# One decoder-layer step with retention, convolution, attention, feed-forward and gated input

A Trainium2 kernel in Tile, and a series of changes to it. Each change is traced through the code, then its result is given.

Weight panels of eight 128 by 128 blocks stream through `prep`, which loads one on the sync queue, rounds it into a float32r `hi` tile on ScalarE and puts the remainder into `lo` on VectorE. For each plane `mm` issues three products per 288-column half, and each half accumulates in its own bank of the eight-bank `psum` pool. The retention and attention branches are generators in `bg`: `unit` calls `pump` after its fourth and eighth planes, and `drain` finishes a branch before its results are used. `handover` finishes one normalization and starts the next by halves, so that TensorE keeps working while `stats` and `residual` run. Tile derives the waits between conflicting accesses to a tile from the order in which the code writes and reads it, and gives out pool slots by tag in the order of first writes.

## The inputs

The reference program's inputs, by name, type and shape:

~~~text
x_prompt: float32 [1, 512, 1024]
x_sample: float32 [8, 8, 1024]
p_prompt: float32 [1, 1, 512, 256]
p_sample: float32 [1, 8, 8, 256]
state_ret: float32 [1, 8, 4, 64, 128]
cache_win_k: float32 [1, 8, 128, 2, 64]
cache_win_v: float32 [1, 8, 128, 2, 64]
state_conv: float32 [1, 8, 2, 512]
g_mix_pre: float32 [1, 1024]
w_in: float32 [1, 1024, 6912]
conv_w: float32 [1, 3, 512]
attn_sinks: float32 [1, 8]
w_branch: float32 [1, 3, 512, 1024]
w_out: float32 [1, 1024, 1024]
g_mix_post: float32 [1, 1024]
g_ffn_pre: float32 [1, 1024]
w_ff1: float32 [1, 1024, 4096]
w_ff2: float32 [1, 4096, 1024]
g_ffn_post: float32 [1, 1024]
g_ple: float32 [1, 1024]
w_ple_gate: float32 [1, 1024, 1024]
w_ple_proj: float32 [1, 256, 1024]
~~~

## The kernel

This version passes the check below.

~~~python
from contextlib import ExitStack
import concourse.bass as bass
import concourse.tile as tile
from concourse import bass_utils, mybir
from concourse._compat import with_exitstack
F32 = mybir.dt.float32
F32R = mybir.dt.float32r
AF = mybir.ActivationFunctionType
ALU = mybir.AluOpType
AX = mybir.AxisListType
P = 128
T = 576
H = 288
NP = 512
EPS = 1e-6
SLOPES = [2.0 ** (-(h + 1)) for h in range(8)]
C_IDENT, C_DMASK, C_QDEC, C_KDEC, C_CDEC, C_DMS, C_QDS, C_KDS, C_DIST, C_ATTS, C_END = (
    0, 128, 640, 1152, 1156, 1158, 1414, 1446, 1478, 1734, 2118)
S_G, S_CW, S_SC, S_SINK, S_SINKS, S_END = 0, 40, 52, 116, 124, 125
def panels():
    out = []
    def cols(name, ms):
        for m in ms:
            out.append([(name, k, m) for k in range(8)])
    cols("rq", range(2))
    cols("rk", range(2))
    cols("rv", range(4))
    cols("rg", range(4))
    for t in range(4):
        cols("cc", [t])
        cols("ch", [t])
        cols("cb", [t])
    for n in ("conv", "ret", "att"):
        if n == "ret":
            cols("ak", [0])
            cols("av", [0])
            cols("aq", range(4))
        for mp in range(4):
            cols("g" + n, [2 * mp])
            out.append([("b" + n, k, m) for m in (2 * mp, 2 * mp + 1) for k in range(4)])
            cols("g" + n, [2 * mp + 1])
    cols("wo", range(8))
    out.append([("pp", k, m) for m in range(4) for k in range(2)])
    for c in range(4):
        cols("f1", range(8 * c, 8 * c + 8))
        out.extend([[("f2", 8 * c + k, m) for k in range(8)] for m in range(8)])
    out.append([("pp", k, m) for m in range(4, 8) for k in range(2)])
    cols("pg", range(8))
    return out
@with_exitstack
def decoder_step(ctx: ExitStack, tc: tile.TileContext, xT, pT, W, consts, smalls, s0q, s0t, ckT, cv,
                 yT, o_rp, o_rs, o_akT, o_avT, o_ck, o_cv, o_conv):
    nc = tc.nc
    V, A, G, PE = nc.vector, nc.scalar, nc.gpsimd, nc.tensor
    cpool = ctx.enter_context(tc.tile_pool(name="cpool", bufs=1))
    big = ctx.enter_context(tc.tile_pool(name="big", bufs=14))
    wst = ctx.enter_context(tc.tile_pool(name="wst", bufs=2))
    whi = ctx.enter_context(tc.tile_pool(name="whi", bufs=3))
    wlo = ctx.enter_context(tc.tile_pool(name="wlo", bufs=3))
    tmp = ctx.enter_context(tc.tile_pool(name="tmp", bufs=5))
    hlf = ctx.enter_context(tc.tile_pool(name="hlf", bufs=3))
    bgt = ctx.enter_context(tc.tile_pool(name="bgt", bufs=5))
    sml = ctx.enter_context(tc.tile_pool(name="sml", bufs=4))
    psum = ctx.enter_context(tc.tile_pool(name="psum", bufs=8, space=bass.MemoryType.PSUM))
    uid = [0]
    def nm(s):
        uid[0] += 1
        return f"{s}{uid[0]}"
    def bigt(dt=F32, s="big"):
        return big.tile([P, 4, T], dt, tag="big", name=nm(s))
    def tmpt(dt=F32):
        return tmp.tile([P, T], dt, tag="tmp", name=nm("tmp"))
    def bgtile(dt=F32):
        return bgt.tile([P, 512], dt, tag="bgt", name=nm("bgt"))
    def bank(s="ps"):
        return psum.tile([P, 512], F32, tag="ps", name=nm(s))
    def halft():
        return hlf.tile([P, H], F32, tag="hlf", name=nm("hlf"))
    class Act8:
        def __init__(self, dt=F32, s="a8", n=2):
            self.t = [bigt(dt, s) for _ in range(n)]
        def __call__(self, k):
            return self.t[k // 4][:, k % 4, :]
    plan = panels()
    wprep = {}
    def prep(j, pieces=1):
        if j >= len(plan) or j in wprep:
            return
        st = wst.tile([P, 8, P], F32, tag="wst", name=nm("wst"))
        hi = whi.tile([P, 8, P], F32R, tag="whi", name=nm("whi"))
        lo = wlo.tile([P, 8, P], F32R, tag="wlo", name=nm("wlo"))
        wprep[j] = (hi, lo)
        n = 8 // pieces
        for q in range(pieces):
            c = slice(n * q, n * q + n)
            nc.sync.dma_start(out=st[:, c, :].rearrange("p k m -> p (k m)"), in_=W[j][:, n * P * q:n * P * q + n * P])
            A.copy(out=hi[:, c, :], in_=st[:, c, :])
            V.tensor_tensor(out=lo[:, c, :], in0=st[:, c, :], in1=hi[:, c, :].bitcast(F32), op=ALU.subtract)
            yield
    pos = [0]
    def need(j):
        for _ in prep(j):
            pass
    def nextw(ahead=2):
        j = pos[0]
        for q in range(j, j + ahead + 1):
            need(q)
        pos[0] += 1
        return wprep.pop(j)
    bg = []
    def pump(n=1):
        for _ in range(n):
            while bg:
                try:
                    next(bg[0])
                    break
                except StopIteration:
                    bg.pop(0)
    def drain():
        while bg:
            pump()
    HS = (slice(0, H), slice(H, T))
    def mm(w, kw, ps, xh, xl, first, last):
        hi, lo = w
        for lhs, rhs, s, e in ((hi, xh, first, False), (hi, xl, False, False), (lo, xh, False, last)):
            for i, p in enumerate(ps):
                if p is not None:
                    PE.matmul(p[:, :H], lhsT=lhs[:, kw, :], rhs=rhs[:, HS[i]], start=s, stop=e)
    def unit(w, xh, xl, kws, ks, half=None):
        ps = [bank("pm") if half in (None, i) else None for i in range(2)]
        n = len(ks)
        for q in range(n):
            mm(w, kws[q], ps, xh(ks[q]), xl(ks[q]), q == 0, q == n - 1)
            if q % 4 == 3:
                pump()
        return ps
    def kgroup(ws, xh, xl, half=None):
        ps = [[bank("pm") if half in (None, i) else None for i in range(2)] for _ in ws]
        for k in range(8):
            for w, p in zip(ws, ps):
                mm(w, k, p, xh(k), xl(k), k == 0, k == 7)
        return ps
    sm = cpool.tile([P, S_END], F32, name="sm")
    A.dma_start(out=sm, in_=smalls)
    X = Act8(F32, "x")
    cst = cpool.tile([P, C_END], F32, name="cst")
    ident = cst[:, C_IDENT:C_IDENT + P]
    ones_d = cpool.tile([P, P], F32, name="ones_d")
    V.memset(ones_d, 1.0 / 1024.0)
    ones_h = cpool.tile([P, P], F32, name="ones_h")
    V.memset(ones_h, 1.0 / 128.0)
    mhalf = cpool.tile([P, 18], F32, name="mhalf")
    V.memset(mhalf, -0.5)
    def gain(i, k):
        return sm[:, S_G + 8 * i + k:S_G + 8 * i + k + 1]
    def rsqrt(v, w, out, c=1.0):
        nb = w // 32
        t1 = tmpt()
        V.transpose(t1[:, :w], v)
        tv = t1[:, :w].rearrange("p (b q) -> p b q", q=32)
        a = sml.tile([P, 18], F32, tag="rs_a", name=nm("rs_a"))
        b = sml.tile([P, 18], F32, tag="rs_b", name=nm("rs_b"))
        d = sml.tile([P, 18], F32, tag="rs_d", name=nm("rs_d"))
        a, b, d = a[:, :nb], b[:, :nb], d[:, :nb]
        V.tensor_scalar(a, tv[:, :, 0], EPS, None, op0=ALU.add)
        G.tensor_tensor(out=b, in0=a, in1=mhalf[:, :nb], op=ALU.pow)
        V.scalar_tensor_tensor(d, b, -0.5 * c, b, op0=ALU.mult, op1=ALU.mult)
        V.tensor_tensor(out=d, in0=d, in1=a, op=ALU.mult)
        t2 = tmpt()
        t2v = t2[:, :w].rearrange("p (b q) -> p b q", q=32)
        V.scalar_tensor_tensor(t2v, d.unsqueeze(2).to_broadcast([P, nb, 32]), 1.5 * c,
                               b.unsqueeze(2).to_broadcast([P, nb, 32]), op0=ALU.add, op1=ALU.mult)
        V.transpose(out, t2[:, :w])
    def stats(sq_sum, rb, i):
        p = bank("pb")
        PE.matmul(p[:, :H], lhsT=ones_d, rhs=sq_sum[:, HS[i]], start=True, stop=True)
        rsqrt(p[:, :H], H, rb[:, HS[i]])
    def sqsum(src, k, acc):
        if k == 0:
            A.activation(acc, src, AF.Square)
        else:
            s = tmpt()
            A.activation(s, src, AF.Square)
            V.tensor_tensor(out=acc, in0=acc, in1=s, op=ALU.add)
    def split_gain(src, gi, k, hi, lo):
        A.activation(hi, src, AF.Copy, scale=gain(gi, k))
        V.scalar_tensor_tensor(lo, src, gain(gi, k), hi.bitcast(F32), op0=ALU.mult, op1=ALU.subtract)
    def split(src, hi, lo):
        A.copy(out=hi, in_=src)
        V.tensor_tensor(out=lo, in0=src, in1=hi.bitcast(F32), op=ALU.subtract)
    def times_r(out, ps, r):
        for i in range(2):
            V.tensor_tensor(out=out[:, HS[i]], in0=ps[i][:, :H], in1=r[:, HS[i]], op=ALU.mult)
    XH, XL = Act8(F32R, "xh"), Act8(F32R, "xl")
    ss = cpool.tile([P, T], F32, tag="ss", name="ss1")
    rb = cpool.tile([P, T], F32, tag="rb", name="rb1")
    for k in range(8):
        A.dma_start(out=X(k), in_=xT[:, k, :])
    first = [prep(0, 4), prep(1, 4)]
    for k in range(8):
        if k % 2 == 0:
            for f in first:
                next(f)
        split_gain(X(k), 0, k, XH(k), XL(k))
    nc.sync.dma_start(out=cst, in_=consts)
    ps_first = kgroup([wprep.pop(0), wprep.pop(1)], XH, XL)
    pos[0] = 2
    for k in range(8):
        sqsum(X(k), k, ss)
    ident_k = list(range(8))
    ps_first.append(unit(nextw(), XH, XL, ident_k, ident_k))
    for i in range(2):
        stats(ss, rb, i)
    def z_unit():
        if ps_first:
            return ps_first.pop(0)
        return unit(nextw(), XH, XL, ident_k, ident_k)
    rq = bigt(F32, "rq")
    rk = bigt(F32, "rk")
    rv = bigt(F32, "rv")
    rg = bigt(F32, "rg")
    G.memset(rq, 0.0)
    for t in range(2):
        ps = z_unit()
        for hh in range(2):
            r = slice(64 * hh, 64 * hh + 64)
            for i in range(2):
                V.tensor_tensor(out=rq[r, 2 * t + hh, HS[i]], in0=ps[i][r, :H], in1=rb[r, HS[i]], op=ALU.mult)
    for t in range(2):
        times_r(rk[:, t, :], z_unit(), rb)
    for t in range(4):
        times_r(rv[:, t, :], z_unit(), rb)
    for t in range(4):
        z = tmpt()
        times_r(z, z_unit(), rb)
        th = tmpt()
        A.activation(th, z, AF.Tanh, scale=0.5)
        V.scalar_tensor_tensor(rg[:, t, :], th, 1.0, z, op0=ALU.add, op1=ALU.mult)
    RH, RL = bigt(F32R, "rh"), bigt(F32R, "rl")
    def ret_out(po, w, c0):
        ov = po[:, :4 * w]
        sq = bgtile()
        A.activation(sq[:, :4 * w], ov, AF.Square)
        yield
        pn = bank("pb")
        PE.matmul(pn[:, :4 * w], lhsT=ones_h, rhs=sq[:, :4 * w], start=True, stop=True)
        rs = bgtile()
        rsqrt(pn[:, :4 * w], 4 * w, rs[:, :4 * w], 0.5)
        t1 = bgtile()
        t1v = t1[:, :4 * w].rearrange("p (h i) -> p h i", h=4)
        V.tensor_tensor(out=t1v, in0=ov.rearrange("p (h i) -> p h i", h=4), in1=rg[:, :, c0:c0 + w], op=ALU.mult)
        V.tensor_tensor(out=t1[:, :4 * w], in0=t1[:, :4 * w], in1=rs[:, :4 * w], op=ALU.mult)
        split(t1v, RH[:, :, c0:c0 + w], RL[:, :, c0:c0 + w])
    def hrow(h):
        return slice(64 * (h % 2), 64 * (h % 2) + 64)
    def ret_gen():
        vt = big.tile([P, 4, T], F32, tag="big", name="vt")
        state = None
        for c in range(4):
            cs = slice(128 * c, 128 * c + 128)
            pv = bank("pb")
            for h in range(4):
                PE.transpose(pv[:, 128 * h:128 * h + 128], rv[:, h, cs], ident)
            vc = vt[:, c, :512]
            A.copy(out=vc, in_=pv)
            pst = bank("pb")
            for h in range(4):
                PE.matmul(pst[:, 128 * h:128 * h + 128], lhsT=rk[:, h // 2, cs], rhs=rq[:, h, cs],
                          start=True, stop=True)
            st = bgtile()
            V.tensor_tensor(out=st, in0=pst, in1=cst[:, C_DMASK:C_DMASK + 512], op=ALU.mult)
            pk = bank("pb")
            for hp in range(2):
                PE.transpose(pk[:, 128 * hp:128 * hp + 128], rk[:, hp, cs], ident)
            kd = bgtile()
            V.tensor_tensor(out=kd[:, :256].rearrange("p (h d) -> p h d", h=4),
                            in0=pk[:, :256].rearrange("p (h d) -> p h d", h=4),
                            in1=cst[:, C_KDEC:C_KDEC + 4].unsqueeze(2).to_broadcast([P, 4, 64]), op=ALU.mult)
            if c:
                qd = bgtile().rearrange("p (h i) -> p h i", h=4)
                V.tensor_tensor(out=qd, in0=rq[:, :, cs],
                                in1=cst[:, C_QDEC:C_QDEC + 512].rearrange("p (h i) -> p h i", h=4), op=ALU.mult)
            yield
            po = bank("pb")
            for h in range(4):
                o = po[:, 128 * h:128 * h + 128]
                PE.matmul(o, lhsT=vc[:, 128 * h:128 * h + 128], rhs=st[:, 128 * h:128 * h + 128], start=True, stop=c == 0)
                if c:
                    PE.matmul(o, lhsT=state[:, h // 2, :], rhs=qd[:, h, :], start=False, stop=True)
            yield
            pu = bank("pb")
            for h in range(4):
                PE.matmul(pu[hrow(h), 128 * (h // 2):128 * (h // 2) + 128], lhsT=kd[:, 64 * h:64 * h + 64],
                          rhs=vc[:, 128 * h:128 * h + 128], start=True, stop=True)
            new = sml.tile([P, 2, P], F32, tag="rstate", name=nm("rstate"), bufs=2)
            if c == 0:
                A.copy(out=new, in_=pu[:, :256].rearrange("p (h e) -> p h e", h=2))
            else:
                for hp in range(2):
                    V.scalar_tensor_tensor(new[:, hp, :], state[:, hp, :], cst[:, C_CDEC + hp:C_CDEC + hp + 1],
                                           pu[:, 128 * hp:128 * hp + 128], op0=ALU.mult, op1=ALU.add)
            state = new
            yield from ret_out(po, 128, 128 * c)
            yield
        G.dma_start(out=o_rp, in_=state)
        ts = slice(NP, T)
        pv = bank("pb")
        for h in range(4):
            PE.transpose(pv[:64, 128 * h:128 * h + 128], rv[:, h, ts], ident)
        vs = bgtile()
        A.copy(out=vs[:64, :], in_=pv[:64, :])
        pst = bank("pb")
        for h in range(4):
            PE.matmul(pst[:64, 64 * h:64 * h + 64], lhsT=rk[:, h // 2, ts], rhs=rq[:, h, ts],
                      start=True, stop=True)
        st = bgtile()
        V.tensor_tensor(out=st[:64, :256], in0=pst[:64, :256], in1=cst[:64, C_DMS:C_DMS + 256], op=ALU.mult)
        qbd = st[:, 256:].rearrange("p (h b g i) -> p h b g i", h=2, b=8, g=2)
        for h in range(4):
            V.tensor_tensor(out=qbd[:, h // 2, :, h % 2, :], in0=rq[:, h, ts].rearrange("p (b i) -> p b i", b=8),
                            in1=cst[:, C_QDS + 8 * h:C_QDS + 8 * h + 8].unsqueeze(1).to_broadcast([P, 8, 8]),
                            op=ALU.mult)
        yield
        pk = bank("pb")
        for hp in range(2):
            PE.transpose(pk[:64, 128 * hp:128 * hp + 128], rk[:, hp, ts], ident)
        ks = bgtile()
        A.copy(out=ks[:64, :256], in_=pk[:64, :256])
        po = bank("pb")
        for h in range(4):
            PE.matmul(po[:, 64 * h:64 * h + 64], lhsT=vs[:64, 128 * h:128 * h + 128], rhs=st[:64, 64 * h:64 * h + 64],
                      start=h == 0, stop=False, skip_group_check=True)
        yield
        pov = po[:, :256].rearrange("p (h b i) -> p h b i", h=4, b=8)
        for hp in range(2):
            for q in range(2):
                s0 = bgtile()
                nc.sync.dma_start(out=s0, in_=s0q[:, hp, 4 * q:4 * q + 4, :].rearrange("p b e -> p (b e)"))
                for b in range(4):
                    PE.matmul(pov[:, 2 * hp:2 * hp + 2, 4 * q + b, :], lhsT=s0[:, 128 * b:128 * b + 128],
                              rhs=qbd[:, hp, 4 * q + b, :, :], start=False, stop=True, skip_group_check=True)
                yield
        yield from ret_out(po, 64, NP)
        yield
        for h in range(4):
            kx = bgtile()
            V.tensor_tensor(out=kx[:64, :].rearrange("p (b d) -> p b d", b=8),
                            in0=ks[:64, 64 * h:64 * h + 64].unsqueeze(1).to_broadcast([64, 8, 64]),
                            in1=cst[:64, C_KDS + 8 * h:C_KDS + 8 * h + 8].unsqueeze(2).to_broadcast([64, 8, 64]),
                            op=ALU.mult)
            s0 = bgtile()
            nc.sync.dma_start(out=s0, in_=s0t[:, h, :])
            yield
            pu = bank("pb")
            PE.matmul(pu, lhsT=vs[:64, 128 * h:128 * h + 128], rhs=kx[:64, :], start=True, stop=True)
            cd = float((1.0 - 2.0 ** (-5.0 - h)) ** 8)
            V.scalar_tensor_tensor(s0, s0, cd, pu, op0=ALU.mult, op1=ALU.add)
            G.dma_start(out=o_rs[:, h, :], in_=s0)
    bg.append(ret_gen())
    CH, CL = bigt(F32R, "ch"), bigt(F32R, "cl")
    co = cpool.tile([P, 4, 18], F32, name="co")
    def conv_tile(t):
        def tap(j):
            return sm[:, S_CW + 3 * t + j:S_CW + 3 * t + j + 1]
        cc = tmpt()
        times_r(cc, z_unit(), rb)
        u = tmp.tile([P, 594], F32, tag="ubuf", name=nm("ubuf"), bufs=1)
        us = u[:, 514:].rearrange("p (b j) -> p b j", j=10)
        G.memset(u[:, 0:2], 0.0)
        G.tensor_copy(out=us[:, :, 0:2], in_=sm[:, S_SC + 16 * t:S_SC + 16 * t + 16].rearrange("p (b j) -> p b j", j=2))
        z = tmpt()
        times_r(z, z_unit(), rb)
        V.tensor_tensor(out=u[:, 2:514], in0=z[:, :NP], in1=cc[:, :NP], op=ALU.mult)
        V.tensor_tensor(out=us[:, :, 2:10], in0=z[:, NP:].rearrange("p (b j) -> p b j", j=8),
                        in1=cc[:, NP:].rearrange("p (b j) -> p b j", j=8), op=ALU.mult)
        y = tmpt()
        for yv, src in ((y[:, :NP], lambda j: u[:, j:j + NP]),
                        (y[:, NP:].rearrange("p (b j) -> p b j", j=8), lambda j: us[:, :, j:j + 8])):
            A.activation(yv, src(0), AF.Copy, scale=tap(0))
            V.scalar_tensor_tensor(yv, src(1), tap(1), yv, op0=ALU.mult, op1=ALU.add)
            V.scalar_tensor_tensor(yv, src(2), tap(2), yv, op0=ALU.mult, op1=ALU.add)
        G.tensor_copy(out=co[:, t, 0:2], in_=u[:, 512:514])
        G.tensor_copy(out=co[:, t, 2:18].rearrange("p (b j) -> p b j", j=2), in_=us[:, :, 8:10])
        cb = tmpt()
        times_r(cb, z_unit(), rb)
        V.tensor_tensor(out=y, in0=y, in1=cb, op=ALU.mult)
        split(y, CH[:, t, :], CL[:, t, :])
    for t in range(4):
        conv_tile(t)
    G.dma_start(out=o_conv, in_=co)
    def grow(g):
        return slice(64 * g, 64 * g + 64)
    def softmax(sv, nh, sink, rec):
        mx = sml.tile([P, 8], F32, tag="mx", name=nm("mx"))[:, :nh]
        nmx = sml.tile([P, 8], F32, tag="nmx", name=nm("nmx"))[:, :nh]
        den = sml.tile([P, 8], F32, tag="den", name=nm("den"))[:, :nh]
        es = sml.tile([P, 8], F32, tag="es", name=nm("es"))[:, :nh]
        V.tensor_reduce(out=mx, in_=sv, axis=AX.X, op=ALU.max)
        V.tensor_tensor(out=mx, in0=mx, in1=sink, op=ALU.max)
        V.tensor_scalar(nmx, mx, -1.0, None, op0=ALU.mult)
        for h in range(nh):
            A.activation(sv[:, h, :], sv[:, h, :], AF.Exp, bias=nmx[:, h:h + 1], accum_out=den[:, h:h + 1])
        V.tensor_tensor(out=es, in0=sink, in1=nmx, op=ALU.add)
        A.activation(es, es, AF.Exp)
        V.tensor_tensor(out=den, in0=den, in1=es, op=ALU.add)
        V.reciprocal(den, den)
        for h in range(nh):
            V.tensor_scalar(sv[:, h, :], sv[:, h, :], den[:, h:h + 1], None, op0=ALU.mult)
    def att_inputs():
        akv = bigt(F32, "akv")
        ak, av = akv[:, 0, :], akv[:, 1, :]
        avt = akv[:, 2:4, :].rearrange("p a b -> p (a b)")
        aq = bigt(F32, "aq")
        times_r(ak, z_unit(), rb)
        G.dma_start(out=o_akT, in_=ak[:, 384:])
        times_r(av, z_unit(), rb)
        G.dma_start(out=o_avT, in_=av[:, 384:])
        for t in range(4):
            ps = z_unit()
            for i in range(2):
                V.scalar_tensor_tensor(aq[:, t, HS[i]], ps[i][:, :H], 0.125, rb[:, HS[i]], op0=ALU.mult, op1=ALU.mult)
        return ak, av, avt, aq
    def att_gen(ak, av, avt, aq):
        AH, AL = ahl
        for q in range(2):
            pv = bank("pb")
            cs = range(4) if q == 0 else range(4, 5)
            for i, c in enumerate(cs):
                w = 128 if c < 4 else 64
                PE.transpose(pv[:w, 128 * i:128 * i + 128], av[:, 128 * c:128 * c + w], ident)
            if q == 0:
                A.copy(out=avt[:, :512], in_=pv)
            else:
                A.copy(out=avt[:64, 512:640], in_=pv[:64, :128])
        sink = sm[:, S_SINK:S_SINK + 8]
        def scores(n):
            w = 128 if n == 0 else 256
            k0 = max(0, 128 * (n - 1))
            s = bigt(F32, "s").rearrange("p a b -> p (a b)")[:, :8 * w].rearrange("p (h k) -> p h k", h=8)
            dist = cst[:, C_DIST + 256 - w:C_DIST + 256]
            for t in range(0, 4, 2):
                p = [bank("pb") for g in range(2)]
                for i in range(2):
                    for g in range(2):
                        PE.matmul(p[g][:, i * w:i * w + w], lhsT=aq[grow(g), t + i, 128 * n:128 * n + 128],
                                  rhs=ak[grow(g), k0:k0 + w], start=True, stop=True)
                for i in range(2):
                    for g in range(2):
                        h = 4 * g + t + i
                        V.scalar_tensor_tensor(s[:, h, :], dist, -SLOPES[h], p[g][:, i * w:i * w + w],
                                               op0=ALU.mult, op1=ALU.add)
                yield
            softmax(s, 8, sink, None)
            return s
        def values(n, s):
            nk = 1 if n == 0 else 2
            po = bank("pb")
            for kh in range(nk):
                chunk = n - nk + 1 + kh
                for g in range(2):
                    pt = bank("pb")
                    for t in range(4):
                        PE.transpose(pt[:, 128 * t:128 * t + 128], s[:, 4 * g + t, 128 * kh:128 * kh + 128], ident)
                    sb = bgtile()
                    A.copy(out=sb, in_=pt)
                    yield
                    PE.matmul(po[grow(g), :], lhsT=avt[:, 128 * chunk + 64 * g:128 * chunk + 64 * g + 64], rhs=sb,
                              start=kh == 0, stop=kh == nk - 1)
            pv = po.rearrange("p (t q) -> p t q", t=4)
            cs = slice(128 * n, 128 * n + 128)
            split(pv, AH[:, :, cs], AL[:, :, cs])
        ckv = [bigt(F32, "ckv").rearrange("p a b -> p (a b)")[:, :2048] for _ in range(1)][0]
        ck = ckv[:, :1024].rearrange("p (b s) -> p b s", b=8)
        cvv = ckv[:, 1024:].rearrange("p (b s) -> p b s", b=8)
        nc.sync.dma_start(out=ck, in_=ckT)
        nc.sync.dma_start(out=cvv, in_=cv)
        aqs = avt[:, 640:896]
        V.tensor_copy(out=aqs.rearrange("p (b t i) -> p t b i", b=8, t=4),
                      in_=aq[:, :, NP:].rearrange("p t (b i) -> p t b i", b=8))
        yield
        sq = [bgtile()[:, :384].rearrange("p (n k) -> p n k", n=2) for _ in range(2)]
        for q in range(2):
            p = bank("pb")
            for n in (2 * q, 2 * q + 1):
                c0 = 192 * (n % 2)
                for j in range(4):
                    b, g = 2 * n + j // 2, j % 2
                    lhs = aqs[grow(g), 32 * b:32 * b + 32]
                    PE.matmul(p[32 * j:32 * j + 32, c0:c0 + 128], lhsT=lhs, rhs=ck[grow(g), b, :], start=True, stop=True,
                              tile_position=(64 * g, 32 * j))
                for j in range(4):
                    b, g = 2 * n + j // 2, j % 2
                    lhs = aqs[grow(g), 32 * b:32 * b + 32]
                    PE.matmul(p[32 * j:32 * j + 32, c0 + 128:c0 + 192], lhsT=lhs, rhs=ak[grow(g), NP:], start=True,
                              stop=True, tile_position=(64 * g, 32 * j))
            pq = p[:, :384].rearrange("p (n k) -> p n k", n=2)
            V.tensor_tensor(out=sq[q][:, :, :128], in0=pq[:, :, :128],
                            in1=cst[:, C_ATTS:C_ATTS + 128].unsqueeze(1).to_broadcast([P, 2, 128]), op=ALU.add)
            V.tensor_tensor(out=sq[q][:, :, 128:], in0=pq[:, :, 128:],
                            in1=cst[:, C_ATTS + 128 + 128 * q:C_ATTS + 256 + 128 * q].rearrange("p (n k) -> p n k", n=2),
                            op=ALU.add)
            softmax(sq[q], 2, sm[:, S_SINKS:S_SINKS + 1].to_broadcast([P, 2]), None)
            yield
        yield
        pt = bank("pb")
        for n in range(4):
            PE.transpose(pt[:, 128 * n:128 * n + 128], sq[n // 2][:, n % 2, :128], ident)
        sc = bgtile()
        A.copy(out=sc, in_=pt)
        pt = bank("pb")
        for n in range(4):
            PE.transpose(pt[:64, 128 * n:128 * n + 128], sq[n // 2][:, n % 2, 128:], ident)
        sn = bgtile()
        A.copy(out=sn[:64, :], in_=pt[:64, :])
        yield
        po = bank("pb")
        snv = sn.rearrange("p (n b g c) -> p n b g c", n=4, b=2, g=2)
        for g in range(2):
            PE.matmul(po[grow(g), :256].rearrange("p (a c) -> p a c", a=8), lhsT=avt[:64, 512 + 64 * g:576 + 64 * g],
                      rhs=snv[:64, :, :, g, :].rearrange("p n b c -> p (n b) c"),
                      start=True, stop=False, skip_group_check=True)
        for b in range(8):
            for g in range(2):
                c0 = 128 * (b // 2) + 64 * (b % 2) + 32 * g
                PE.matmul(po[grow(g), 32 * b:32 * b + 32], lhsT=cvv[:, b, 64 * g:64 * g + 64], rhs=sc[:, c0:c0 + 32],
                          start=False, stop=True, skip_group_check=True)
        pv = po[:, :256].rearrange("p (b t i) -> p t b i", b=8, t=4)
        y = bgtile()
        yv = y[:, :256].rearrange("p (t b i) -> p t b i", t=4, b=8)
        A.copy(out=yv, in_=pv)
        y4 = y[:, :256].rearrange("p (t c) -> p t c", t=4)
        split(y4, AH[:, :, NP:], AL[:, :, NP:])
        G.dma_start(out=o_ck, in_=ck[:, :, 8:])
        G.dma_start(out=o_cv, in_=cvv[8:, :, :])
        prev = None
        for n in range(4):
            s = yield from scores(n)
            if prev is not None:
                yield from values(n - 1, prev)
            prev = s
        yield from values(3, prev)
    acc = Act8(F32, "acc")
    MH, ML = None, None
    bh_bl = {"conv": (CH, CL), "ret": (RH, RL)}
    for n, name in enumerate(("conv", "ret", "att")):
        if n == 1:
            att_in = att_inputs()
            drain()
            ahl = bh_bl["att"] = bigt(F32R, "ah"), bigt(F32R, "al")
            bg.append(att_gen(*att_in))
        if n == 2:
            drain()
            MH, ML = Act8(F32R, "mh"), Act8(F32R, "ml")
        bh, bl = bh_bl[name]
        wb = None
        for m in range(8):
            gps = unit(nextw(), XH, XL, ident_k, ident_k)
            z = tmpt()
            times_r(z, gps, rb)
            A.activation(z, z, AF.Tanh, scale=0.5)
            if m % 2 == 0:
                wb = nextw()
            bps = unit(wb, lambda k: bh[:, k, :], lambda k: bl[:, k, :], [4 * (m % 2) + k for k in range(4)], range(4))
            dst = acc(m) if n == 0 else tmpt()
            for i in range(2):
                V.scalar_tensor_tensor(dst[:, HS[i]], z[:, HS[i]], 1.0, bps[i][:, :H], op0=ALU.add, op1=ALU.mult)
            if n:
                V.tensor_tensor(out=acc(m), in0=acc(m), in1=dst, op=ALU.add)
            if n == 2:
                A.activation(MH(m), acc(m), AF.Copy, scale=0.5)
                V.scalar_tensor_tensor(ML(m), acc(m), 0.5, MH(m).bitcast(F32), op0=ALU.mult, op1=ALU.subtract)
    X1 = Act8(F32, "x1")
    for k in range(8):
        nc.sync.dma_start(out=X1(k), in_=xT[:, k, :])
    pps = []
    def pp_inputs():
        php = bigt(F32R, "php")
        PH, PL = php[:, 0:2, :], php[:, 2:4, :]
        for k in range(2):
            t = tmpt()
            nc.sync.dma_start(out=t, in_=pT[:, k, :])
            A.activation(PH[:, k, :], t, AF.Copy, scale=0.5)
            V.scalar_tensor_tensor(PL[:, k, :], t, 0.5, PH[:, k, :].bitcast(F32), op0=ALU.mult, op1=ALU.subtract)
        return PH, PL
    def pp_unit(w, m, pp, PH, PL):
        ps = unit(w, lambda k: PH[:, k, :], lambda k: PL[:, k, :], [2 * m, 2 * m + 1], range(2))
        for i in range(2):
            A.copy(out=pp[:, m, HS[i]], in_=ps[i][:, :H])
    def addsq(ssx, src, i, first):
        if first:
            A.activation(ssx[:, HS[i]], src, AF.Square)
        else:
            t = halft()
            A.activation(t, src, AF.Square)
            V.tensor_tensor(out=ssx[:, HS[i]], in0=ssx[:, HS[i]], in1=t, op=ALU.add)
    def handover(hin, lin, evac, src, gn, tag):
        php = pp_inputs()
        pp = bigt(F32, "pp")
        pps.append(pp)
        XH, XL = Act8(F32R, "xh" + tag), Act8(F32R, "xl" + tag)
        ra = cpool.tile([P, T], F32, tag="rb", name="ra" + tag)
        rn = cpool.tile([P, T], F32, tag="rn", name="rn" + tag)
        ssn = cpool.tile([P, T], F32, tag="ssn", name="ssn" + tag)
        def residual(i, ks):
            for k in ks:
                h, t = HS[i], halft()
                V.tensor_tensor(out=t, in0=src(k)[:, h], in1=ra[:, h], op=ALU.mult)
                V.tensor_tensor(out=X1(k)[:, h], in0=X1(k)[:, h], in1=t, op=ALU.add)
                split_gain(X1(k)[:, h], gn, k, XH(k)[:, h], XL(k)[:, h])
        def squares(i):
            for k in range(8):
                addsq(ssn, X1(k)[:, HS[i]], i, k == 0)
        w = []
        for q in range(3):
            w.append(nextw())
            evac(5 + q, unit(w[q], hin, lin, ident_k, ident_k, 0), 0)
        for q in range(3):
            ps = unit(w[q], hin, lin, ident_k, ident_k, 1)
            if q == 0:
                stats(evac.ss, ra, 0)
                residual(0, range(0, 3))
            evac(5 + q, ps, 1)
            residual(0, range(3 * q, min(3 * q + 3, 8)) if q else ())
        wp = nextw()
        for m in range(4):
            pp_unit(wp, m, pp, *php)
        stats(evac.ss, ra, 1)
        squares(0)
        w = [nextw(0)]
        pa, pb = [unit(w[0], XH, XL, ident_k, ident_k, 0)], []
        w.append(nextw(0))
        w.append(nextw(0))
        residual(1, range(8))
        pa.append(unit(w[1], XH, XL, ident_k, ident_k, 0))
        stats(ssn, rn, 0)
        pa.append(unit(w[2], XH, XL, ident_k, ident_k, 0))
        squares(1)
        for q in range(3):
            pb.append(unit(w[q], XH, XL, ident_k, ident_k, 1))
        need(pos[0])
        stats(ssn, rn, 1)
        return XH, XL, rn, [[a[0], b[1]] for a, b in zip(pa, pb)]
    mix = Act8(F32, "mix")
    def evac_mix(m, ps, half=None):
        for i in range(2):
            if half in (None, i):
                A.activation(mix(m)[:, HS[i]], ps[i][:, :H], AF.Copy, scale=gain(1, m))
                addsq(evac_mix.ss, ps[i][:, :H], i, m == 0)
    evac_mix.ss = cpool.tile([P, T], F32, tag="ss", name="ss2")
    for m in range(5):
        evac_mix(m, unit(nextw(), MH, ML, ident_k, ident_k))
    XH, XL, rb, ps_first = handover(MH, ML, evac_mix, mix, 2, "2")
    f = Act8(F32, "f")
    def evac_f(m, ps, half=None, c=3):
        for i in range(2):
            if half in (None, i):
                fm = f(m)[:, HS[i]]
                if c == 0:
                    A.copy(out=fm, in_=ps[i][:, :H])
                else:
                    V.tensor_tensor(out=fm, in0=fm, in1=ps[i][:, :H], op=ALU.add)
                if c == 3:
                    addsq(evac_f.ss, fm, i, m == 0)
                    A.activation(fm, fm, AF.Copy, scale=gain(3, m))
    evac_f.ss = cpool.tile([P, T], F32, tag="ss", name="ss4")
    for c in range(4):
        FH, FL = Act8(F32R, "fh"), Act8(F32R, "fl")
        for m in range(8):
            ps = z_unit()
            t = tmpt()
            for i in range(2):
                V.scalar_tensor_tensor(t[:, HS[i]], ps[i][:, :H], 0.0, rb[:, HS[i]], op0=ALU.max, op1=ALU.mult)
            A.activation(FH(m), t, AF.Square)
            V.tensor_tensor(out=t, in0=t, in1=t, op=ALU.mult)
            V.tensor_tensor(out=FL(m), in0=t, in1=FH(m).bitcast(F32), op=ALU.subtract)
        for m in range(8 if c < 3 else 5):
            evac_f(m, unit(nextw(), FH, FL, ident_k, ident_k), None, c)
    XH, XL, rb, ps_first = handover(FH, FL, evac_f, f, 4, "3")
    for m in range(8):
        if m == 7:
            w = nextw()
            ps = [unit(w, XH, XL, ident_k, ident_k, i)[i] for i in range(2)]
        else:
            ps = z_unit()
        z = tmpt()
        for i in range(2):
            zi = z[:, HS[i]]
            V.tensor_tensor(out=zi, in0=ps[i][:, :H], in1=rb[:, HS[i]], op=ALU.mult)
            A.activation(zi, zi, AF.Tanh, scale=0.5)
            V.scalar_tensor_tensor(zi, zi, 1.0, pps[m // 4][:, m % 4, HS[i]], op0=ALU.add, op1=ALU.mult)
            V.tensor_tensor(out=X1(m)[:, HS[i]], in0=X1(m)[:, HS[i]], in1=zi, op=ALU.add)
            nc.sync.dma_start(out=yT[:, m, HS[i]], in_=X1(m)[:, HS[i]])
def _constants():
    import numpy as np
    c = np.zeros((P, C_END), np.float64)
    lg = np.log1p(-np.exp2(-5.0 - np.arange(4)))
    i = np.arange(128)
    c[:, C_IDENT:C_IDENT + P] = np.eye(P)
    diff = i[None, :] - i[:, None]
    for h in range(4):
        c[:, C_DMASK + 128 * h:C_DMASK + 128 * h + 128] = np.where(diff >= 0, np.exp(lg[h] * np.maximum(diff, 0)), 0) / 8
        r = slice(64 * (h % 2), 64 * (h % 2) + 64)
        c[:, C_QDEC + 128 * h:C_QDEC + 128 * h + 128] = np.exp(lg[h] * (i + 1.0))
        c[:, C_KDEC + h] = np.exp(lg[h] * (127.0 - i)) / 8
        c[r, C_CDEC + h // 2] = np.exp(lg[h] * 128)
        j = np.arange(64)
        same = (j[:, None] // 8 == j[None, :] // 8) & (j[None, :] >= j[:, None])
        c[:64, C_DMS + 64 * h:C_DMS + 64 * h + 64] = np.where(
            same, np.exp(lg[h] * np.maximum(j[None, :] - j[:, None], 0)), 0) / 8
        c[:, C_QDS + 8 * h:C_QDS + 8 * h + 8] = np.exp(lg[h] * (np.arange(8) + 1.0))
        c[:64, C_KDS + 8 * h:C_KDS + 8 * h + 8] = np.where(
            j[:, None] // 8 == np.arange(8)[None, :], np.exp(lg[h] * (7.0 - j % 8))[:, None], 0) / 8
    dist = 128 + i[:, None] - np.arange(256)[None, :]
    c[:, C_DIST:C_DIST + 256] = np.where((dist >= 0) & (dist < 128), dist, 1e32)
    for p in range(P):
        j, t, q = p // 32, (p % 32) // 8, p % 8
        slope = SLOPES[4 * (j % 2) + t]
        for n in range(4):
            b = 2 * n + j // 2
            o = C_ATTS + 128 + 64 * n
            dc = 128 + q - i
            c[p, C_ATTS:C_ATTS + 128] = np.where(dc < 128, -slope * dc, -1e30)
            k = np.arange(64)
            dn = q - k % 8
            c[p, o:o + 64] = np.where((k // 8 == b) & (dn >= 0), -slope * dn, -1e30)
    return c.astype(np.float32)
_OUTS = [("yT", (P, 8, T)), ("o_rp", (P, 2, P)), ("o_rs", (P, 4, 512)), ("o_akT", (P, 192)), ("o_avT", (P, 192)),
         ("o_ck", (P, 8, 120)), ("o_cv", (120, 8, P)), ("o_conv", (P, 4, 18))]
def kernel(x_prompt, x_sample, p_prompt, p_sample, state_ret, cache_win_k, cache_win_v, state_conv,
           g_mix_pre, w_in, conv_w, attn_sinks, w_branch, w_out, g_mix_post,
           g_ffn_pre, w_ff1, w_ff2, g_ffn_post, g_ple, w_ple_gate, w_ple_proj):
    import numpy as np
    import concourse.bacc as _bacc
    from concourse.bass_utils import run_bass_kernel_spmd as _run
    a = np.asarray
    def feature_major(xp, xs):
        x = np.concatenate([a(xp).reshape(NP, -1), a(xs).reshape(T - NP, -1)], axis=0)
        return np.ascontiguousarray(x.T.reshape(-1, P, T).transpose(1, 0, 2))
    w = a(w_in)[0]
    heads = [64 * (4 * g + t) + d for t in range(4) for g in range(2) for d in range(64)]
    wb = a(w_branch)[0]
    mats = {
        "rq": w[:, 0:256], "rk": w[:, 256:512], "rv": w[:, 512:1024], "rg": w[:, 1024:1536],
        "aq": w[:, 1536:2048][:, heads], "ak": w[:, 2048:2176], "av": w[:, 2176:2304],
        "cb": w[:, 2304:2816], "cc": w[:, 2816:3328], "ch": w[:, 3328:3840],
        "gret": w[:, 3840:4864], "gatt": w[:, 4864:5888], "gconv": w[:, 5888:6912],
        "bret": wb[0], "batt": wb[1][heads], "bconv": wb[2],
        "wo": a(w_out)[0], "f1": a(w_ff1)[0], "f2": a(w_ff2)[0], "pg": a(w_ple_gate)[0], "pp": a(w_ple_proj)[0],
    }
    plan = panels()
    W = np.empty((len(plan), P, 8, P), np.float32)
    for j, tiles in enumerate(plan):
        for q, (name, k, m) in enumerate(tiles):
            W[j, :, q, :] = mats[name][128 * k:128 * k + 128, 128 * m:128 * m + 128]
    s0 = a(state_ret)[0]
    sinks = a(attn_sinks)[0]
    smalls = np.concatenate(
        [a(g)[0].reshape(8, P).T for g in (g_mix_pre, g_mix_post, g_ffn_pre, g_ffn_post, g_ple)]
        + [a(conv_w)[0].reshape(3, 4, P).transpose(2, 1, 0).reshape(P, 12),
           a(state_conv)[0].reshape(8, 2, 4, P).transpose(3, 2, 0, 1).reshape(P, 64),
           np.broadcast_to(sinks[None, :], (P, 8)),
           np.broadcast_to(sinks.reshape(1, 2, 4, 1), (2, 2, 4, 8)).reshape(P, 1)], axis=1)
    arrays = {
        "xT": feature_major(x_prompt, x_sample),
        "pT": feature_major(a(p_prompt)[0], a(p_sample)[0]),
        "W": W.reshape(len(plan), P, 8 * P),
        "consts": _constants(),
        "smalls": smalls,
        "s0q": s0.reshape(8, 2, 2, 64, P).transpose(2, 3, 1, 0, 4).reshape(P, 2, 8, P),
        "s0t": s0.transpose(3, 1, 0, 2).reshape(P, 4, 512),
        "ckT": a(cache_win_k)[0].reshape(8, P, P).transpose(2, 0, 1),
        "cv": a(cache_win_v)[0].reshape(8, P, P).transpose(1, 0, 2),
    }
    arrays = {n: np.ascontiguousarray(v) for n, v in arrays.items()}
    nc = _bacc.Bacc("TRN2", target_bir_lowering=False, num_devices=1)
    args = [nc.dram_tensor("in_" + n, v.shape, F32, kind="ExternalInput").ap() for n, v in arrays.items()]
    args += [nc.dram_tensor("out_" + n, s, F32, kind="ExternalOutput").ap() for n, s in _OUTS]
    with tile.TileContext(nc) as tc:
        decoder_step(tc, *args)
    r = _run(nc, [{"in_" + n: v for n, v in arrays.items()}], core_ids=[0])
    o = {n: a(r.results[0]["out_" + n]) for n, _ in _OUTS}
    y = o["yT"].transpose(2, 1, 0).reshape(T, 1024)
    win = []
    for new, old in ((o["o_akT"], o["o_ck"].transpose(1, 2, 0)), (o["o_avT"], o["o_cv"].transpose(1, 0, 2))):
        new = new.T
        win.append((new[:128].reshape(1, 1, 128, 2, 64),
                    np.concatenate([old, new[128:].reshape(8, 8, P)], axis=1).reshape(1, 8, 128, 2, 64)))
    conv = o["o_conv"]
    conv_p = conv[:, :, :2].transpose(2, 1, 0).reshape(1, 1, 2, 512)
    conv_s = conv[:, :, 2:].reshape(P, 4, 8, 2).transpose(2, 3, 1, 0).reshape(1, 8, 2, 512)
    ret_p = o["o_rp"].reshape(2, 64, 2, P).transpose(2, 0, 1, 3).reshape(1, 1, 4, 64, P)
    ret_s = o["o_rs"].reshape(P, 4, 8, 64).transpose(2, 1, 3, 0).reshape(1, 8, 4, 64, P)
    outs = (y[:NP].reshape(1, NP, 1024), y[NP:].reshape(8, 8, 1024), ret_p, win[0][0], win[1][0], conv_p,
            ret_s, win[0][1], win[1][1], conv_s)
    return tuple(np.ascontiguousarray(v) for v in outs)
~~~

## The check

Each version is built for the chip and then run in the instruction-level simulator with its race detector on. The run must end, and the outputs must be finite and agree with the reference within bounds. A version can fail by a data race (a PSUM bank conflict among them), a semaphore race, a deadlock, NaN or inf, wrong values, a read of memory that it has not written, or a refusal by the build. The simulator fills memory that was never written with NaN and refuses most reads of bytes that still belong to an earlier tile. Tile gives a tile its slot at its first write; tiles of one tag take their slots in the order in which the code first writes them, while other ready work may be reordered; a deadlock over slots is found when the kernel is built.

## Change 1, to the kernel above

~~~diff
--- before.py
+++ after.py
@@ -194,13 +194,16 @@
     XH, XL = Act8(F32R, "xh"), Act8(F32R, "xl")
     ss = cpool.tile([P, T], F32, tag="ss", name="ss1")
     rb = cpool.tile([P, T], F32, tag="rb", name="rb1")
+    first = [prep(0, 2), prep(1, 2)]
     for k in range(8):
-        A.dma_start(out=X(k), in_=xT[:, k, :])
-    first = [prep(0, 4), prep(1, 4)]
-    for k in range(8):
-        if k % 2 == 0:
-            for f in first:
-                next(f)
+        if k in (0, 4):
+            next(first[0])
+        if k in (0, 1):
+            nc.sync.dma_start(out=X(k), in_=xT[:, k, :])
+        elif k % 2 == 0:
+            nc.sync.dma_start(out=X.t[k // 4][:, k % 4:k % 4 + 2, :], in_=xT[:, k:k + 2, :])
+        if k in (0, 4):
+            next(first[1])
         split_gain(X(k), 0, k, XH(k), XL(k))
     nc.sync.dma_start(out=cst, in_=consts)
     ps_first = kgroup([wprep.pop(0), wprep.pop(1)], XH, XL)
@@ -211,7 +214,12 @@
     ps_first.append(unit(nextw(), XH, XL, ident_k, ident_k))
     for i in range(2):
         stats(ss, rb, i)
+    waiting = []
     def z_unit():
+        if waiting:
+            ps_first.append(unit(nextw(), XH, XL, ident_k, ident_k))
+            drain()
+            waiting.clear()
         if ps_first:
             return ps_first.pop(0)
         return unit(nextw(), XH, XL, ident_k, ident_k)
@@ -241,6 +249,7 @@
         ov = po[:, :4 * w]
         sq = bgtile()
         A.activation(sq[:, :4 * w], ov, AF.Square)
+        yield
         yield
         pn = bank("pb")
         PE.matmul(pn[:, :4 * w], lhsT=ones_h, rhs=sq[:, :4 * w], start=True, stop=True)
@@ -281,12 +290,14 @@
                 V.tensor_tensor(out=qd, in0=rq[:, :, cs],
                                 in1=cst[:, C_QDEC:C_QDEC + 512].rearrange("p (h i) -> p h i", h=4), op=ALU.mult)
             yield
+            yield
             po = bank("pb")
             for h in range(4):
                 o = po[:, 128 * h:128 * h + 128]
                 PE.matmul(o, lhsT=vc[:, 128 * h:128 * h + 128], rhs=st[:, 128 * h:128 * h + 128], start=True, stop=c == 0)
                 if c:
                     PE.matmul(o, lhsT=state[:, h // 2, :], rhs=qd[:, h, :], start=False, stop=True)
+            yield
             yield
             pu = bank("pb")
             for h in range(4):
@@ -301,6 +312,7 @@
                                            pu[:, 128 * hp:128 * hp + 128], op0=ALU.mult, op1=ALU.add)
             state = new
             yield from ret_out(po, 128, 128 * c)
+            yield
             yield
         G.dma_start(out=o_rp, in_=state)
         ts = slice(NP, T)
@@ -321,6 +333,7 @@
                             in1=cst[:, C_QDS + 8 * h:C_QDS + 8 * h + 8].unsqueeze(1).to_broadcast([P, 8, 8]),
                             op=ALU.mult)
         yield
+        yield
         pk = bank("pb")
         for hp in range(2):
             PE.transpose(pk[:64, 128 * hp:128 * hp + 128], rk[:, hp, ts], ident)
@@ -331,6 +344,7 @@
             PE.matmul(po[:, 64 * h:64 * h + 64], lhsT=vs[:64, 128 * h:128 * h + 128], rhs=st[:64, 64 * h:64 * h + 64],
                       start=h == 0, stop=False, skip_group_check=True)
         yield
+        yield
         pov = po[:, :256].rearrange("p (h b i) -> p h b i", h=4, b=8)
         for hp in range(2):
             for q in range(2):
@@ -340,7 +354,9 @@
                     PE.matmul(pov[:, 2 * hp:2 * hp + 2, 4 * q + b, :], lhsT=s0[:, 128 * b:128 * b + 128],
                               rhs=qbd[:, hp, 4 * q + b, :, :], start=False, stop=True, skip_group_check=True)
                 yield
+                yield
         yield from ret_out(po, 64, NP)
+        yield
         yield
         for h in range(4):
             kx = bgtile()
@@ -350,6 +366,7 @@
                             op=ALU.mult)
             s0 = bgtile()
             nc.sync.dma_start(out=s0, in_=s0t[:, h, :])
+            yield
             yield
             pu = bank("pb")
             PE.matmul(pu, lhsT=vs[:64, 128 * h:128 * h + 128], rhs=kx[:64, :], start=True, stop=True)
@@ -614,31 +631,41 @@
         for q in range(3):
             w.append(nextw())
             evac(5 + q, unit(w[q], hin, lin, ident_k, ident_k, 0), 0)
+        def later(f, *a):
+            yield
+            f(*a)
+            yield
+        bg.append(later(stats, evac.ss, ra, 0))
+        pump()
         for q in range(3):
             ps = unit(w[q], hin, lin, ident_k, ident_k, 1)
-            if q == 0:
-                stats(evac.ss, ra, 0)
-                residual(0, range(0, 3))
             evac(5 + q, ps, 1)
-            residual(0, range(3 * q, min(3 * q + 3, 8)) if q else ())
+            residual(0, ((), (0, 1), (2, 3))[q])
         wp = nextw()
-        for m in range(4):
-            pp_unit(wp, m, pp, *php)
+        pp_unit(wp, 0, pp, *php)
+        residual(0, (4, 5))
+        pp_unit(wp, 1, pp, *php)
+        residual(0, (6, 7))
+        pp_unit(wp, 2, pp, *php)
         stats(evac.ss, ra, 1)
         squares(0)
+        pp_unit(wp, 3, pp, *php)
         w = [nextw(0)]
         pa, pb = [unit(w[0], XH, XL, ident_k, ident_k, 0)], []
         w.append(nextw(0))
         w.append(nextw(0))
-        residual(1, range(8))
+        residual(1, range(4))
         pa.append(unit(w[1], XH, XL, ident_k, ident_k, 0))
         stats(ssn, rn, 0)
+        residual(1, range(4, 8))
         pa.append(unit(w[2], XH, XL, ident_k, ident_k, 0))
         squares(1)
         for q in range(3):
             pb.append(unit(w[q], XH, XL, ident_k, ident_k, 1))
         need(pos[0])
-        stats(ssn, rn, 1)
+        bg.append(later(stats, ssn, rn, 1))
+        pump()
+        waiting.append(1)
         return XH, XL, rn, [[a[0], b[1]] for a, b in zip(pa, pb)]
     mix = Act8(F32, "mix")
     def evac_mix(m, ps, half=None):
~~~

The change loads `X` and the first weight panels in fewer transfers, adds yields to `ret_gen` and `ret_out`, and defers two `stats` calls in `handover` through `bg`, one into `z_unit`. Two things are to be checked: whether `ra` is written before `residual` reads it, and whether `psum` can give the deferred `stats(ssn, rn, 1)` a bank beside the units in `ps_first`.

`bg` is empty when `handover` begins, since the attention branch started with `drain()`. The `pump()` after `bg.append(later(stats, evac.ss, ra, 0))` stops at the first `yield`. The next `unit`, at q of 0, pumps twice: after four planes `stats` runs, after eight the generator ends. `residual` gets `()` at q of 0 and `(0, 1)` at q of 1, so half 0 of `ra` is written before it is read.

`handover` returns three units, `[[a[0], b[1]] for a, b in zip(pa, pb)]`, which hold six banks. The first `z_unit` of the feed-forward loop finds `waiting` set and issues another `unit`, whose first plane writes two more: eight of `bufs=8`. Its first `pump` then runs `stats(ssn, rn, 1)`, whose `p = bank("pb")` is a ninth.

A bank of those units is released only after the `V.scalar_tensor_tensor` with `op0=ALU.max`, which writes `t = tmpt()`. Tag `tmp` is first written in code order, so `t` follows `t1` in `rsqrt`; `V.transpose(t1[:, :w], v)` reads the ninth bank. The bank waits for `t`, `t` for `t1`, and `t1` for the bank.

Verdict: it deadlocks.

Result: the version deadlocked.

~~~text
DeadlockException: Deadlock detected!
Tile pb815_6043 (needed by I-6044, InstMatmult from kernel.py::176) is waiting for a slot of tag 'ps' of pool 'psum' (bufs=8); all of that tag's slots are held by pm768_5760, pm776_5811, pm787_5870, pm795_5917, pm796_5942, pm797_5967, pm813_6017, pm814_6018.
Tile whi832_6168 (needed by I-6171, InstTensorCopy from kernel.py::97) is waiting for a slot of tag 'whi' of pool 'whi' (bufs=3); all of that tag's slots are held by whi808_6006, whi811_6012, whi826_6106.
Tile wst843_6291 (needed by I-6294, InstDMACopy from kernel.py::96) is waiting for a slot of tag 'wst' of pool 'wst' (bufs=2); all of that tag's slots are held by wst831_6167, wst837_6229.
If the tiles on a line above must be live at the same time, raise bufs= for their tag or give some of them another tag.
[cut]
~~~

## Change 2, to the kernel above

~~~diff
--- before.py
+++ after.py
@@ -194,13 +194,16 @@
     XH, XL = Act8(F32R, "xh"), Act8(F32R, "xl")
     ss = cpool.tile([P, T], F32, tag="ss", name="ss1")
     rb = cpool.tile([P, T], F32, tag="rb", name="rb1")
+    first = [prep(0, 2), prep(1, 2)]
     for k in range(8):
-        A.dma_start(out=X(k), in_=xT[:, k, :])
-    first = [prep(0, 4), prep(1, 4)]
-    for k in range(8):
-        if k % 2 == 0:
-            for f in first:
-                next(f)
+        if k in (0, 4):
+            next(first[0])
+        if k in (0, 1):
+            nc.sync.dma_start(out=X(k), in_=xT[:, k, :])
+        elif k % 2 == 0:
+            nc.sync.dma_start(out=X.t[k // 4][:, k % 4:k % 4 + 2, :], in_=xT[:, k:k + 2, :])
+        if k in (0, 4):
+            next(first[1])
         split_gain(X(k), 0, k, XH(k), XL(k))
     nc.sync.dma_start(out=cst, in_=consts)
     ps_first = kgroup([wprep.pop(0), wprep.pop(1)], XH, XL)
~~~

The change prepares the first two weight panels in two pieces each instead of four and moves the `X` loads to the sync queue, planes 2 to 7 in pairs. Two things are to be checked: whether both panels' `hi` and `lo` are completely written before `kgroup` reads them, and whether every `X(k)` plane is loaded before `split_gain` reads it.

With `pieces` of 2, `n` is 4: the first `next` on a `prep` generator writes planes 0 to 3 of `hi` and `lo`, the second writes planes 4 to 7. Panel 0 is advanced by `next(first[0])` and panel 1 by `next(first[1])`, both at k of 0 and k of 4. Each piece's load, `A.copy` and subtraction stand before its `yield`, so after two calls all eight planes of both panels are written, and `kgroup` comes after the loop. The two panels take one `wst` slot each, of two, and two of three `whi` and `wlo` slots.

Planes 0 and 1 of `X` are loaded singly; k of 2, 4 and 6 load planes 2 and 3, 4 and 5, 6 and 7. The slice `k % 4:k % 4 + 2` is 2:4, 0:2 and 2:4, so no pair leaves its four-plane tile. Each `split_gain` follows its plane's load, in the same iteration or, for planes 3, 5 and 7, one later. The sync queue's issue order does not prove arrival; Tile makes each reader wait for the transfer that wrote its plane. `cst` is still loaded after the loop.

Verdict: it passes the check.

Result: the version passed the check.

## Change 3, to the kernel above

~~~diff
--- before.py
+++ after.py
@@ -614,25 +614,33 @@
         for q in range(3):
             w.append(nextw())
             evac(5 + q, unit(w[q], hin, lin, ident_k, ident_k, 0), 0)
+        def later(f, *a):
+            yield
+            f(*a)
+            yield
+        bg.append(later(stats, evac.ss, ra, 0))
+        pump()
         for q in range(3):
             ps = unit(w[q], hin, lin, ident_k, ident_k, 1)
-            if q == 0:
-                stats(evac.ss, ra, 0)
-                residual(0, range(0, 3))
             evac(5 + q, ps, 1)
-            residual(0, range(3 * q, min(3 * q + 3, 8)) if q else ())
+            residual(0, ((), (0, 1), (2, 3))[q])
         wp = nextw()
-        for m in range(4):
-            pp_unit(wp, m, pp, *php)
+        pp_unit(wp, 0, pp, *php)
+        residual(0, (4, 5))
+        pp_unit(wp, 1, pp, *php)
+        residual(0, (6, 7))
+        pp_unit(wp, 2, pp, *php)
         stats(evac.ss, ra, 1)
         squares(0)
+        pp_unit(wp, 3, pp, *php)
         w = [nextw(0)]
         pa, pb = [unit(w[0], XH, XL, ident_k, ident_k, 0)], []
         w.append(nextw(0))
         w.append(nextw(0))
-        residual(1, range(8))
+        residual(1, range(4))
         pa.append(unit(w[1], XH, XL, ident_k, ident_k, 0))
         stats(ssn, rn, 0)
+        residual(1, range(4, 8))
         pa.append(unit(w[2], XH, XL, ident_k, ident_k, 0))
         squares(1)
         for q in range(3):
~~~

The change runs the first `stats` of `handover` through `bg` inside a later `unit`, and spreads the `residual` calls among the `pp_unit` calls and the units that follow them. Two things are to be checked: whether the deferred `stats` writes half 0 of `ra` before `residual` reads it, and whether `residual` covers all eight planes of each half before `squares` and the units read them.

`evac.ss` has all eight planes of half 0 when `later` is queued: five from the caller's loop and three from `evac(5 + q, ..., 0)`. `bg` is otherwise empty, and `pump()` leaves the generator at its first `yield`. The half-1 `unit` at q of 0 pumps after its fourth plane, which runs `stats(evac.ss, ra, 0)`, and after its eighth, which ends the generator. `residual` gets `()` at q of 0 and planes 0 and 1 at q of 1, so its reads of `ra` follow the write. That `unit` holds one bank and `stats` one, and the `evac` calls up to q of 1 stand ahead of the first plane of `residual`, so they free their banks without needing `ra`.

For half 0 the calls cover (0, 1), (2, 3), (4, 5) and (6, 7), all ahead of `squares(0)` and of the first unit that reads the new `XH` and `XL`. For half 1, `stats(evac.ss, ra, 1)` precedes `residual(1, range(4))` and `residual(1, range(4, 8))`. The units on `XH` and `XL` between them pass half 0, and `mm` skips the other half because its bank is `None`. `squares(1)` and the three half-1 units follow both calls. The last `stats` takes a seventh bank beside the six of `pa` and `pb`.

Verdict: it passes the check.

Result: the version passed the check.

## Change 4, on top of change 3

~~~diff
--- before.py
+++ after.py
@@ -211,7 +211,12 @@
     ps_first.append(unit(nextw(), XH, XL, ident_k, ident_k))
     for i in range(2):
         stats(ss, rb, i)
+    waiting = []
     def z_unit():
+        if waiting:
+            ps_first.append(unit(nextw(), XH, XL, ident_k, ident_k))
+            drain()
+            waiting.clear()
         if ps_first:
             return ps_first.pop(0)
         return unit(nextw(), XH, XL, ident_k, ident_k)
@@ -241,6 +246,7 @@
         ov = po[:, :4 * w]
         sq = bgtile()
         A.activation(sq[:, :4 * w], ov, AF.Square)
+        yield
         yield
         pn = bank("pb")
         PE.matmul(pn[:, :4 * w], lhsT=ones_h, rhs=sq[:, :4 * w], start=True, stop=True)
@@ -281,12 +287,14 @@
                 V.tensor_tensor(out=qd, in0=rq[:, :, cs],
                                 in1=cst[:, C_QDEC:C_QDEC + 512].rearrange("p (h i) -> p h i", h=4), op=ALU.mult)
             yield
+            yield
             po = bank("pb")
             for h in range(4):
                 o = po[:, 128 * h:128 * h + 128]
                 PE.matmul(o, lhsT=vc[:, 128 * h:128 * h + 128], rhs=st[:, 128 * h:128 * h + 128], start=True, stop=c == 0)
                 if c:
                     PE.matmul(o, lhsT=state[:, h // 2, :], rhs=qd[:, h, :], start=False, stop=True)
+            yield
             yield
             pu = bank("pb")
             for h in range(4):
@@ -331,6 +339,7 @@
             PE.matmul(po[:, 64 * h:64 * h + 64], lhsT=vs[:64, 128 * h:128 * h + 128], rhs=st[:64, 64 * h:64 * h + 64],
                       start=h == 0, stop=False, skip_group_check=True)
         yield
+        yield
         pov = po[:, :256].rearrange("p (h b i) -> p h b i", h=4, b=8)
         for hp in range(2):
             for q in range(2):
@@ -340,7 +349,9 @@
                     PE.matmul(pov[:, 2 * hp:2 * hp + 2, 4 * q + b, :], lhsT=s0[:, 128 * b:128 * b + 128],
                               rhs=qbd[:, hp, 4 * q + b, :, :], start=False, stop=True, skip_group_check=True)
                 yield
+                yield
         yield from ret_out(po, 64, NP)
+        yield
         yield
         for h in range(4):
             kx = bgtile()
@@ -350,6 +361,7 @@
                             op=ALU.mult)
             s0 = bgtile()
             nc.sync.dma_start(out=s0, in_=s0t[:, h, :])
+            yield
             yield
             pu = bank("pb")
             PE.matmul(pu, lhsT=vs[:64, 128 * h:128 * h + 128], rhs=kx[:64, :], start=True, stop=True)
@@ -646,7 +658,9 @@
         for q in range(3):
             pb.append(unit(w[q], XH, XL, ident_k, ident_k, 1))
         need(pos[0])
-        stats(ssn, rn, 1)
+        bg.append(later(stats, ssn, rn, 1))
+        pump()
+        waiting.append(1)
         return XH, XL, rn, [[a[0], b[1]] for a, b in zip(pa, pb)]
     mix = Act8(F32, "mix")
     def evac_mix(m, ps, half=None):
~~~

The change doubles several yields in `ret_gen` and `ret_out`, and defers the last `stats` of `handover` into an extra unit that `z_unit` issues when `waiting` is set. Two things are to be checked: whether `ret_gen` still finishes before its results in `RH` and `RL` are read, and whether a `psum` bank can become free for `stats(ssn, rn, 1)` while `ps_first` holds its units.

`ret_gen` writes `RH` and `RL` through `ret_out`, and only the branch `"ret"` reads them, at n of 1. The convolution branch before it uses `CH` and `CL`. At n of 1 `drain()` loops on `while bg`, so it runs the generator to its end however many times it yields, and the branch's `unit` calls come afterwards. The extra yields raise the number of pumps and move the generator's later steps to later units.

At the end of `handover` each of three units keeps `a[0]` and `b[1]`: six banks. `later` is then pumped to its first `yield`, leaving `stats(ssn, rn, 1)` unissued. The first `z_unit` of the feed-forward loop calls `unit` before popping anything; plane 0 writes both of its banks, and all eight are taken. After plane 3 its `pump` issues `stats`, whose matmul needs a ninth bank.

The four waiting units are read by `V.scalar_tensor_tensor(t[:, HS[i]], ps[i][:, :H], 0.0, rb[:, HS[i]], op0=ALU.max, op1=ALU.mult)`. Each such `t` has tag `tmp` and must be first written after `t1` and `t2` of the deferred `rsqrt`. `t1` is transposed out of the ninth bank. No bank is released before `t`, and `t` cannot be written before that bank exists, so the build finds a closed circle.

Verdict: it deadlocks.

Result: the version deadlocked.

~~~text
DeadlockException: Deadlock detected!
Tile pb815_6058 (needed by I-6059, InstMatmult from kernel.py::176) is waiting for a slot of tag 'ps' of pool 'psum' (bufs=8); all of that tag's slots are held by pm768_5775, pm776_5826, pm787_5885, pm795_5932, pm796_5957, pm797_5982, pm813_6032, pm814_6033.
Tile whi832_6183 (needed by I-6186, InstTensorCopy from kernel.py::97) is waiting for a slot of tag 'whi' of pool 'whi' (bufs=3); all of that tag's slots are held by whi808_6021, whi811_6027, whi826_6121.
Tile wst843_6306 (needed by I-6309, InstDMACopy from kernel.py::96) is waiting for a slot of tag 'wst' of pool 'wst' (bufs=2); all of that tag's slots are held by wst831_6182, wst837_6244.
If the tiles on a line above must be live at the same time, raise bufs= for their tag or give some of them another tag.
[cut]
~~~
